# A change to a kernel

A Trainium2 kernel in Tile. Each change is traced through the code before it is run; then its result is given, and at the end why.

## The inputs

From the reference program:

~~~python
D_MODEL = 1024
BATCH = 1
SEQ = 1024
DEPTH = 1
CHUNK = 64
D_MIX = D_MODEL
CONV_WIDTH = D_MIX // 2
CONV_GROUPS = 8
CONV_K = 3
HGRN_WIDTH = D_MIX - CONV_WIDTH
HGRN_HEADS = 4
HGRN_DK = HGRN_WIDTH // HGRN_HEADS
HGRN_DV = HGRN_WIDTH // HGRN_HEADS
N_PROJ_SLOTS = 7
PROJ_WIDTH = 3 * CONV_WIDTH + 4 * HGRN_WIDTH
MEM_LEN = 256
XATTN_HEADS = 4
XATTN_HEAD_DIM = D_MODEL // XATTN_HEADS
N_GROUPS = 4
EXPERTS_PER_GROUP = 4
N_EXPERTS = N_GROUPS * EXPERTS_PER_GROUP
TOPK_IN_GROUP = 2
D_EXPERT = D_MODEL // 2
EPS = 1e-6
kernel_name = "hymba_conv_hgrn2_xattn_hiermoe_block"
_drawn_inputs = setup_inputs
def setup_inputs(seed: int = 0) -> dict:
    key = jax.random.key(seed)
    ks = jax.random.split(key, 24)
    f32 = jnp.float32
    def nrm(k, shape, scale):
        return jax.random.normal(k, shape, f32) * scale
    def gain(k, shape):
        return 1.0 + 0.02 * jax.random.normal(k, shape, f32)
    return {
        "x": jax.random.normal(ks[0], (BATCH, SEQ, D_MODEL), f32),
        "mem": jax.random.normal(ks[1], (BATCH, MEM_LEN, D_MODEL), f32),
        "mix_norm": gain(ks[2], (DEPTH, D_MODEL)),
        "w_in": nrm(ks[3], (DEPTH, D_MODEL, PROJ_WIDTH), D_MODEL ** -0.5),
        "conv_w": nrm(ks[4], (DEPTH, CONV_K, CONV_WIDTH), CONV_K ** -0.5),
        "hgrn_lb": jax.random.normal(ks[5], (DEPTH + 1, HGRN_WIDTH), f32),
        "hgrn_norm": gain(ks[6], (DEPTH, HGRN_WIDTH)),
        "w_out": nrm(ks[7], (DEPTH, D_MIX, D_MODEL), D_MIX ** -0.5),
        "xattn_norm": gain(ks[8], (DEPTH, D_MODEL)),
        "mem_norm": gain(ks[9], (DEPTH, D_MODEL)),
        "w_q": nrm(ks[10], (DEPTH, D_MODEL, D_MODEL), D_MODEL ** -0.5),
        "w_kv": nrm(ks[11], (DEPTH, D_MODEL, 2 * D_MODEL), D_MODEL ** -0.5),
        "w_o": nrm(ks[12], (DEPTH, D_MODEL, D_MODEL), D_MODEL ** -0.5),
        "ffn_norm": gain(ks[13], (DEPTH, D_MODEL)),
        "w_group": nrm(ks[14], (DEPTH, D_MODEL, N_GROUPS), D_MODEL ** -0.5),
        "b_group": nrm(ks[15], (DEPTH, N_GROUPS), 0.01),
        "w_expert": nrm(ks[16], (DEPTH, D_MODEL, N_EXPERTS), D_MODEL ** -0.5),
        "b_expert": nrm(ks[17], (DEPTH, N_EXPERTS), 0.01),
        "w_gate": nrm(ks[18], (DEPTH, N_EXPERTS, D_MODEL, D_EXPERT), D_MODEL ** -0.5),
        "w_up": nrm(ks[19], (DEPTH, N_EXPERTS, D_MODEL, D_EXPERT), D_MODEL ** -0.5),
        "w_down": nrm(ks[20], (DEPTH, N_EXPERTS, D_EXPERT, D_MODEL), D_EXPERT ** -0.5),
        "final_norm": gain(ks[21], (D_MODEL,)),
    }
def setup_inputs(seed=0):
    import zlib
    import numpy as np
    out = dict(_drawn_inputs(seed))
    spreads = {}
    factors = {'hgrn_norm': 3.512,
     'xattn_norm': 7.599,
     'mem_norm': 8.0,
     'ffn_norm': 2.733,
     'b_group': 64.0,
     'b_expert': 24.082,
     'final_norm': 7.539}
    for name, (base, spread) in spreads.items():
        noise = np.random.default_rng([zlib.crc32(name.encode()), seed]).standard_normal(out[name].shape)
        drawn = base * np.exp(spread * noise) if base else spread * noise
        out[name] = __import__('jax').numpy.asarray(drawn.astype(out[name].dtype))
    for name, factor in factors.items():
        out[name] = (out[name] * factor).astype(out[name].dtype)
    return out
~~~

## The kernel

This version passes the check below. Parts that the changes do not touch are left out, as marked.

~~~python
from collections import deque
from contextlib import ExitStack
import concourse.bass as bass
import concourse.tile as tile
from concourse import mybir
from concourse._compat import with_exitstack
F32 = mybir.dt.float32
F32R = mybir.dt.float32r
BF16 = mybir.dt.bfloat16
I32 = mybir.dt.int32
U32 = mybir.dt.uint32
U8 = mybir.dt.uint8
AF = mybir.ActivationFunctionType
ALU = mybir.AluOpType
AX = mybir.AxisListType
PE = mybir.EngineType.PE
ACT = mybir.EngineType.Activation
DVE = mybir.EngineType.DVE
PSUM = bass.MemoryType.PSUM
POOL = mybir.EngineType.Pool
DRAM = bass.MemoryType.DRAM
P = 128
T = 1024
D = 1024
NT = T // P
ND = D // P
HALF = 512
M = 256
NH = 4
NE = 16
DE = 512
EPS = 1e-6
N_SLOTS = 48
STEP = 1.5 * 2.0 ** 30
RAW = 8
ORDER = [4 * g + j for j in range(4) for g in range(4)]
LEVELS = (1, 2, 4, 8, 16, 32, 64)
ALIGNED = 16
NM = 4
B32 = 32
V_MIX, V_XAT, V_MEM, V_FFN, V_CONV, V_LB, V_HN = 0, 8, 16, 24, 32, 44, 52
V_N = 56
C_BASE = 3 * P
C_PCOL = C_BASE + NE
C_BLANK = C_PCOL + NT
C_BIAS = C_BLANK + 1
C_NEVER = C_BIAS + 24
C_WR = C_NEVER + NT * 8
C_N = C_WR + ND * 24
MODES = "ABABABAB"
START = 12
FILL = 2
LAG = 2
class Slots:
    def __init__(self, pool, prefix, n, shape):
        self.pool, self.prefix, self.shape = pool, prefix, list(shape)
        self.free = deque(range(n))
        self.held = {}
    def get(self, dt=F32, shape=None):
        i = self.free.popleft()
        t = self.pool.tile(list(shape or self.shape), dt, tag=f"{self.prefix}{i}", bufs=1, name=f"{self.prefix}{i}")
        self.held[id(t)] = (i, t)
        return t
    def put(self, *tiles):
        for t in tiles:
            self.free.append(self.held.pop(id(t))[0])
    def left(self):
        return len(self.free)
@with_exitstack
def block_kernel(ctx: ExitStack, tc: tile.TileContext, A):
    nc = tc.nc
    act, dve, pool, pe, sp = nc.scalar, nc.vector, nc.gpsimd, nc.tensor, nc.sync
    HS = [slice(0, HALF), slice(HALF, T)]
    cut = lambda i: slice(i * P, (i + 1) * P)
    const = ctx.enter_context(tc.tile_pool(name="const", bufs=1))
    small = ctx.enter_context(tc.tile_pool(name="small", bufs=2))
    slots = Slots(ctx.enter_context(tc.tile_pool(name="slots", bufs=1)), "s", N_SLOTS, (P, T))
    banks = Slots(ctx.enter_context(tc.tile_pool(name="banks", bufs=1, space=PSUM)), "b", 8, (P, HALF))
    half = Slots(ctx.enter_context(tc.tile_pool(name="half", bufs=1)), "h", 3, (P, HALF))
    dram = ctx.enter_context(tc.tile_pool(name="dram", bufs=1, space=DRAM))
    now = [0.0]
    sides = []
    def spent(ns):
        now[0] += ns
    def side(gen, wait=0.0):
        s = [now[0] + wait, gen]
        sides.append(s)
        return s
    def step(s):
        try:
            gap = next(s[1])
            s[0] = now[0] + gap
            return True
        except StopIteration:
            sides.remove(s)
            return False
    def advance(ns):
        spent(ns)
        for s in list(sides):
            if s in sides and now[0] >= s[0]:
                step(s)
    def finish(s):
        while s in sides:
            step(s)
    ident = const.tile([P, P], F32, name="ident")
    vecs = const.tile([P, V_N], F32, name="vecs")
    ones = const.tile([P, P], F32, name="ones")
    warm = const.tile([P, 1], F32, name="warm")
    mhalf = const.tile([P, 8], F32, name="mhalf")
    tri_b = const.tile([P, P], BF16, name="tri_b")
    ones_b = const.tile([P, P], BF16, name="ones_b")
    base_b = const.tile([P, NE], BF16, name="base_b")
# ... lines 113 to 117 left out
    def busy(ps, n, after=None):
        for i in range(n):
            pe.matmul(ps[:, i % 2 * M:(i % 2 + 1) * M], ones_b if after is None else after, ones.bitcast(BF16),
                      start=True, stop=True)
    NX = T + P
    y_dram = dram.tile([8, P, T], F32, name="y_dram")
    h3d = dram.tile([NX, D], F32, name="h3d")
    acd = dram.tile([NX, D], F32, name="acd")
    def split_hi(hi, src, scale=None):
        if scale is None:
            act.copy(hi, src)
        else:
            act.activation(hi, src, AF.Copy, scale=scale)
    def split_lo(hi, lo, src, scale=None, eng=None):
        if scale is None:
            (eng or dve).tensor_tensor(lo, src, hi.bitcast(F32), op=ALU.subtract)
        else:
            dve.scalar_tensor_tensor(lo, src, scale, hi.bitcast(F32), op0=ALU.mult, op1=ALU.subtract)
    def split(hi, lo, src, scale=None):
        split_hi(hi, src, scale)
        split_lo(hi, lo, src, scale)
    def rstd_cols(out, ss, n):
        w = ss.shape[1]
        pool.tensor_scalar(out, ss, 1.0 / n, EPS, op0=ALU.mult, op1=ALU.add)
        pool.tensor_tensor(out, out, mhalf[:, 0:w], op=ALU.pow)
    class Stream:
        def __init__(self):
            self.jobs, self.flying, self.ready, self.half = deque(), deque(), {}, None
            self.limit, self.reserve, self.clock, self.depth, self.whole = 3, 0, 0.0, 2, False
            self.n, self.pooled, self.raw = 0, (), None
        def add(self, key, src, scale=None):
            self.jobs.append((key, src, scale))
        def load(self):
            while self.jobs and len(self.flying) < self.depth and (self.raw or self.raw is None and slots.left() > self.reserve):
                key, src, scale = self.jobs.popleft()
                w = slots.get() if self.raw is None else self.raw.popleft()
                sp.dma_start(w, src)
                self.clock = max(self.clock, now[0] + 2000.0) + 1500.0
                self.flying.append((key, w, scale, self.clock))
        def high(self):
            key, w, scale, _ = self.flying.popleft()
            hi, lo = slots.get(F32R), slots.get(F32R)
            split_hi(hi, w, scale)
            self.half = (key, w, scale, hi, lo)
        def low(self):
            key, w, scale, hi, lo = self.half
            self.half = None
            self.n += 1
            split_lo(hi, lo, w, scale, pool if self.n % 12 in self.pooled else dve)
            self.spare(w)
            self.ready[key] = (hi, lo)
            self.load()
        def spare(self, *ws):
            if self.raw is None:
                slots.put(*ws)
            else:
                self.raw.extend(ws)
        def run(self):
            while True:
                self.load()
                if self.half:
                    self.low()
                    yield 0.0
                elif (self.flying and (self.whole or now[0] >= self.flying[0][3]) and len(self.ready) < self.limit
                        and slots.left() >= 2 + self.reserve):
                    self.high()
                    if self.whole:
                        self.low()
                        yield 0.0
                    else:
                        yield 1200.0
                else:
                    yield 0.0
        def get(self, key):
            while key not in self.ready:
                self.load()
                if not self.half:
                    self.high()
                self.low()
            return self.ready[key]
        def drop(self, key):
            slots.put(*self.ready.pop(key))
    W = Stream()
    side(W.run())
    def products(ps, lh, ll, rh, rl, first, last):
        pe.matmul(ps, lh, rh, start=first, stop=False)
        pe.matmul(ps, lh, rl, start=False, stop=False)
        pe.matmul(ps, ll, rh, start=False, stop=last)
    def transposes(src, half):
        pt = banks.get()
        for c in range(4):
            pe.transpose(pt[:, cut(c)], src[:, cut(half * 4 + c)], ident)
        spent(440)
        return pt
    CB, CC, CX, HQ, HF, HI, HG = 0, 4, 8, 12, 16, 20, 24
    SEQ = [CC, CX, CB]
# ... lines 214 to 217 left out
    xh, xl = [None] * ND, [None] * ND
    def load_x(k):
        xr = slots.get()
        for hs in HS:
            sp.dma_start(xr[:, hs], A["xT"][:, k, hs])
        xh[k], xl[k] = slots.get(F32R), slots.get(F32R)
        return xr
    def split_x(k, xr):
        for hs in HS:
            split(xh[k][:, hs], xl[k][:, hs], xr[:, hs], vecs[:, V_MIX + k:V_MIX + k + 1])
        slots.put(xr)
# ... lines 229 to 234 left out
    def load_w0(c):
        for i in SEQ[:2]:
            sp.dma_start(w0[i][0][:, c], A["w_in"][i][:, c])
    def split_w0(c):
        for i in SEQ[:2]:
            w, hi, lo = w0[i]
            split(hi[:, c], lo[:, c], w[:, c])
    x0 = load_x(0)
    for c in pieces[0:2]:
        load_w0(c)
    xs = [load_x(1)]
# ... lines 246 to 262 left out
    tri, iota, steps = (cst[:, cut(i)] for i in range(3))
    base, pcol, blank = cst[:, C_BASE:C_PCOL], cst[:, C_PCOL:C_BLANK], cst[:, C_BLANK:C_BIAS]
# ... lines 265 to 269 left out
    eye = const.tile([P, B32], F32, name="eye")
    ssx = const.tile([P, NT], F32, name="ssx")
    rx = const.tile([P, NT], F32, name="rx")
    rbc = slots.get()
    lb = const.tile([P, 4], F32, name="lb")
    oml = const.tile([P, 4], F32, name="oml")
# ... lines 276 to 279 left out
    def begin():
        mx = small.tile([P, 4], F32, name="mx")
        e0 = small.tile([P, 4], F32, name="e0")
        e1 = small.tile([P, 4], F32, name="e1")
# ... lines 284 to 328 left out
    def proj_mm(ps, i, k, hf):
        wh, wl = W.ready[("in", i)]
        products(ps, wh[:, cut(k)], wl[:, cut(k)], xh[k][:, HS[hf]], xl[k][:, HS[hf]], k == 0, k == ND - 1)
# ... lines 332 to 386 left out
        def gates():
            act.activation(f, z, AF.Sigmoid)
            yield 1300.0
            act.activation(k, z, AF.Sigmoid, scale=-1.0)
            slots.put(z)
            dve.tensor_scalar(f, f, oml[:, c], lb[:, c], op0=ALU.mult, op1=ALU.add)
            yield 1300.0
            dve.tensor_scalar(k, k, oml[:, c], None, op0=ALU.mult)
# ... lines 395 to 400 left out
        def silu():
            act.activation(sg, gg, AF.Sigmoid)
            yield 1300.0
            dve.tensor_tensor(gg, gg, sg, op=ALU.mult)
            slots.put(sg)
# ... lines 406 to 410 left out
    def hgrn(h, f, k, q, vt, gg):
# ... lines 412 to 482 left out
        S = slots.get()
# ... lines 484 to 500 left out
        on = slots.get()
        sso = small.tile([P, NT], F32, tag="sso", name="sso")
        ro = small.tile([P, NT], F32, tag="ro", name="ro")
# ... lines 504 to 561 left out
        gu = [("gu", e, k) for k in range(ND)]
# ... lines 563 to 568 left out
    def memory():
        ms = [slots.get() for _ in range(2)]
        mr = [slots.get() for _ in range(2)]
        ssm = small.tile([P, 2], F32, name="ssm")
        rm = small.tile([P, 2], F32, name="rm")
        rmb = const.tile([P, M], F32, name="rmb")
        dg = const.tile([P, M], F32, name="dg")
# ... lines 576 to 613 left out
    def kv_part(i, e, lo):
        key = (i, e // 4, lo)
        if key not in kvt:
            kvt[key] = slots.get(F32R)
        return kvt[key][:, (e % 4) * M:(e % 4 + 1) * M]
    for i in range(16):
        wh, wl = W.get(("kv", i))
# ... lines 621 to 623 left out
        ps = banks.get()
# ... lines 625 to 635 left out
    ss2 = const.tile([P, NT], F32, name="ss2")
    r2 = const.tile([P, NT], F32, name="r2")
    for t in range(NT):
        pool.dma_start(x1[t], A["x"][cut(t), :])
    ys = [W.get(("y", j)) for j in range(8)]
    def transposed(src, out, kill=False):
        hi, lo = slots.get(F32R), slots.get(F32R)
        out.append((hi, lo))
        for hf in range(2):
            pt = transposes(src, hf)
            if hf == 1 and kill:
                slots.put(src)
            split_hi(hi[:, HS[hf]], pt)
            yield 600.0
            split_lo(hi[:, HS[hf]], lo[:, HS[hf]], pt)
            banks.put(pt)
            yield 600.0
# ... lines 653 to 698 left out
    for key in list(kvt):
        if key[0] == 0:
            slots.put(kvt.pop(key))
    def rows_times(x, wh, wl, then):
        hi, lo = x
        for n in range(2):
            ps = banks.get()
            for k in range(8):
                products(ps, hi[:, cut(k)], lo[:, cut(k)], wh[k][:, HS[n]], wl[k][:, HS[n]], k == 0, k == 7)
                advance(648)
            then(n, ps)
            banks.put(ps)
        slots.put(hi, lo)
    prob = []
    def softmax(t):
        r = r2[:, t:t + 1]
        mx = small.tile([P, 4], F32, tag="smx", name="mx")
        sm = small.tile([P, 4], F32, tag="ssm_", name="sm")
        pb = slots.get()
        prob.append(pb)
        def then(n, ps):
            m2 = mx[:, 2 * n:2 * n + 2]
            dve.tensor_reduce(m2, ps.rearrange("p (h m) -> p h m", h=2), axis=AX.X, op=ALU.max)
            dve.tensor_scalar(m2, m2, r, -1.0, op0=ALU.mult, op1=ALU.mult)
            for h in range(2 * n, 2 * n + 2):
                act.activation(pb[:, h * M:(h + 1) * M], ps[:, (h % 2) * M:(h % 2 + 1) * M], AF.Exp,
                               scale=r, bias=mx[:, h:h + 1], accum_out=sm[:, h:h + 1])
            s2 = sm[:, 2 * n:2 * n + 2]
            dve.reciprocal(s2, s2)
            for h in range(2 * n, 2 * n + 2):
                dve.tensor_scalar(pb[:, h * M:(h + 1) * M], pb[:, h * M:(h + 1) * M], sm[:, h:h + 1], None,
                                  op0=ALU.mult)
# ... lines 731 to 766 left out
    two = const.tile([P, 1], I32, name="two")
    bits = const.tile([P, NE], F32, name="bits")
    for e in range(NE):
        pool.memset(bits[:, e:e + 1], 2.0 ** e)
    more = const.tile([P, 1], I32, name="more")
    idf = const.tile([P, P], F32, name="idf")
    idi = const.tile([P, P], I32, name="idi")
    wts = const.tile([P, P], F32, name="wts")
    pid, pwt = banks.get(), banks.get()
    sel = []
    def route(t, x2, gap):
        tt = lambda name, shape, dt=F32: small.tile([P] + list(shape), dt, tag="rt_" + name, bufs=2, name=name)
# ... lines 779 to 781 left out
        def logits(ks):
            for k in ks:
                for b in range(0, P, B32):
                    pe.matmul(pl[b:b + B32, 0:24], xT[:, k * P + b:k * P + b + B32], wr[:, k, :],
                              start=(k == 0), stop=(k == ND - 1))
            spent(100 * len(ks))
# ... lines 788 to 811 left out
        def largest(name, v):
            m, i = tt("m" + name, [8]), tt("i" + name, [8], U32)
            dve.max(m, v)
            dve.max_index(i, m, v)
            return m, i
# ... lines 817 to 832 left out
        me, ie = largest("e", el)
        oh = tt("oh", [2, 4])
        dve.tensor_tensor(oh, iota[:, None, 0:4].to_broadcast([P, 2, 4]),
                          ie[:, 0:2, None].to_broadcast([P, 2, 4]), op=ALU.is_equal)
        O = const.tile([P, 2, 4, 4], BF16, name=f"sel{t}")
        dve.tensor_tensor(O, ohg[:, None, :, None].to_broadcast([P, 2, 4, 4]),
                          oh[:, :, None, :].to_broadcast([P, 2, 4, 4]), op=ALU.mult)
        sel.append(O.rearrange("p j g e -> p j (g e)"))
        yield gap
        pk_ = banks.get()
        pe.matmul(pk_[:, 0:NE], ones_b, base_b, start=True, stop=False)
        for u in range(t):
            for j in range(2):
                pe.matmul(pk_[:, 0:NE], ones_b, sel[u][:, j], start=False, stop=False)
        for j in range(2):
            pe.matmul(pk_[:, 0:NE], tri_b, sel[t][:, j], start=False, stop=(j == 1))
        spent(60 * t)
        rk = tt("rk", [2, NE])
        dve.tensor_tensor(rk, sel[t], pk_[:, None, 0:NE].to_broadcast([P, 2, NE]), op=ALU.mult)
        banks.put(pk_)
        rr, up, lo, row = (tt(n, [2]) for n in ("rr", "up", "lo", "row"))
        dve.tensor_reduce(rr, rk, axis=AX.X, op=ALU.add)
        dve.tensor_scalar(up, rr, 0.5 - P / 2, STEP, op0=ALU.add, op1=ALU.add)
        dve.scalar_tensor_tensor(lo, up, STEP, rr, op0=ALU.subtract, op1=ALU.subtract)
        dve.tensor_scalar(up, up, STEP, None, op0=ALU.subtract)
        dve.tensor_scalar(row, lo, pcol[:, t:t + 1], None, op0=ALU.add)
        yield gap
        ov = slots.get(F32R, (P, 2, 4, P))
        for j in range(2):
            dve.tensor_scalar(ov[:, j, 0], iota, lo[:, j:j + 1], 0.0, op0=ALU.add, op1=ALU.is_equal)
            dve.tensor_scalar(ov[:, j, 1], steps, up[:, j:j + 1], row[:, j:j + 1], op0=ALU.is_equal, op1=ALU.mult)
        yield gap
        for j in range(2):
            pe.matmul(pid[:, 0:P], ov[:, j, 0], ov[:, j, 1], start=(t == 0 and j == 0),
                      stop=(t == NT - 1 and j == 1))
        spent(220)
        if t == NT - 1:
            dve.tensor_scalar(idi, pid[:, 0:P], blank, None, op0=ALU.add)
            pc = banks.get()
            for u in range(NT):
                for j in range(2):
                    pe.matmul(pc[:, 0:NE], ones_b, sel[u][:, j], start=(u + j == 0), stop=(u + j == NT))
            cf = tt("cf", [NE])
            cw = tt("cw", [1])
            mc = tt("mc", [1])
            dve.tensor_reduce(mc, pc[:, 0:NE], axis=AX.X, op=ALU.max)
            dve.tensor_scalar(more, mc, float(2 * P), None, op0=ALU.is_gt)
            dve.scalar_tensor_tensor(cf, pc[:, 0:NE], float(P), bits, op0=ALU.is_gt, op1=ALU.mult)
            dve.tensor_reduce(cw, cf, axis=AX.X, op=ALU.add)
            dve.tensor_copy(two, cw)
            banks.put(pc)
            dve.tensor_scalar(idf, pid[:, 0:P], blank, None, op0=ALU.add)
        yield gap
        pool.dma_start(acd[cut(t), :], x2)
        slots.put(x2)
        ng, n1, sg, x2_, dn = (tt(n, [1]) for n in ("ng", "n1", "sg", "x2", "dn"))
        eg = tt("eg", [4])
        w2, wh, wl = tt("w2", [2]), tt("wh", [2], F32R), tt("wl", [2], F32R)
        dve.tensor_scalar(ng, mg[:, 0:1], -1.0, None, op0=ALU.mult)
        dve.tensor_scalar(n1, me[:, 0:1], -1.0, None, op0=ALU.mult)
# ... lines 893 to 896 left out
        dve.tensor_tensor(w2[:, 1:2], w2[:, 0:1], x2_, op=ALU.mult)
        split(wh, wl, w2)
        yield gap
        for j in range(2):
            for a, w in enumerate((wh, wl)):
                dve.tensor_scalar(ov[:, j, 2 + a], steps, up[:, j:j + 1], w[:, j:j + 1].bitcast(F32),
                                  op0=ALU.is_equal, op1=ALU.mult)
        yield gap
        for j in range(2):
            pe.matmul(pwt[:, 0:2 * P], ov[:, j, 0], ov[:, j, 2:4], start=(t == 0 and j == 0),
                      stop=(t == NT - 1 and j == 1))
        slots.put(ov)
        if t == NT - 1:
            act.copy(wts, pwt[:, 0:P])
            dve.tensor_tensor(wts, wts, pwt[:, P:2 * P], op=ALU.add)
    rs, rl = deque(), []
    W.limit, W.reserve = 99, 8
    for t in range(NT):
        x = xts.popleft()
        s = side(transposed(prob[t + 1], xts, kill=True), 1500.0) if t + 1 < NT else None
        def then(n, ps, t=t):
            dve.tensor_tensor(x1[t][:, HS[n]], ps, x1[t][:, HS[n]], op=ALU.add)
            if t == NT - 1 and n == 0:
                rl.append(route(t, x1[t], 0.0))
                next(rl[0])
        rows_times(x, vh, vl, then)
        if s is not None:
            finish(s)
        if t + 1 < NT:
            rs.append(side(route(t, x1[t], 1500.0), 1300.0))
        if len(rs) > 2 or t == NT - 2:
            finish(rs.popleft())
    for r in rs:
# ... lines 930 to 935 left out
    W.limit, W.reserve, W.depth = 0, 0, 4
    def slot(e, i):
        return idi[:, e * 8 + i:e * 8 + i + 1], wts[:, e * 8 + i:e * 8 + i + 1]
    xg = [slots.get() for _ in range(2)]
    og = [slots.get() for _ in range(2)]
    x0_bufs = deque([slots.get(F32R) for _ in range(2)] for _ in range(2))
    x1_buf = [slots.get(F32R) for _ in range(2)]
    hid = [slots.get(F32R) for _ in range(2)]
    gu_banks = [banks.get() for _ in range(4)]
    dn_banks = [banks.get() for _ in range(2)]
    turn_banks = [banks.get() for _ in range(2)]
    out_banks = dn_banks, gu_banks[2:4]
    for t in xg:
        pool.memset(t, 0.0)
    def gather(ix, to):
        rows = bass.IndirectOffsetOnAxis(ap=ix, axis=0)
        pool.indirect_dma_start(out=to, out_offset=None, in_=h3d, in_offset=rows,
                                bounds_check=T - 1, oob_is_err=False)
    def turned(i, x, src=None):
        src = src or xg[i]
        ops = []
        for h, pt in enumerate(turn_banks):
            for c in range(4):
                pe.transpose(pt[:, cut(c)], src[:, cut(4 * h + c)], ident)
            ops += [lambda h=h, pt=pt: split_hi(x[0][:, HS[h]], pt),
                    lambda h=h, pt=pt: split_lo(x[0][:, HS[h]], x[1][:, HS[h]], pt)]
        return ops
    def gate_up(i, x, w, k):
        xh, xl = (x_[:, cut(k)] for x_ in x)
        wh, wl = w
        for lh, r, first, last in ((xh, wh, k == 0, False), (xh, wl, False, False), (xl, wh, False, k == ND - 1)):
            for n in range(2):
                pe.matmul(gu_banks[2 * i + n], lh, r[:, HS[n]], start=first, stop=last)
    def hidden(i):
        act.activation(hrow[i], gu_banks[2 * i], AF.Silu)
        dve.tensor_tensor(hrow[i], hrow[i], gu_banks[2 * i + 1], op=ALU.mult)
    def over(i):
        pt = turn_banks[i]
        for c in range(4):
            pe.transpose(pt[:, cut(c)], hrow[i][:, cut(c)], ident)
        split_hi(hid[i][:, HS[0]], pt)
        split_lo(hid[i][:, HS[0]], hid[i][:, HS[1]], pt)
    def down(i, w, k):
        hh, hl = hid[i][:, cut(k)], hid[i][:, cut(4 + k)]
        wh, wl = w
        for lh, r, first, last in ((hh, wh, k == 0, False), (hh, wl, False, False), (hl, wh, False, k == 3)):
            for n in range(2):
                pe.matmul(out_banks[i][n], lh, r[:, HS[n]], start=first, stop=last)
    def weighted(i, wcol):
        for n in range(2):
            act.activation(og[i][:, HS[n]], out_banks[i][n], AF.Copy, scale=wcol)
    def add_rows(i, ix):
        rows = bass.IndirectOffsetOnAxis(ap=ix, axis=0)
        pool.indirect_dma_start(out=acd, in_=og[i], in_offset=None, compute_op=ALU.add, out_offset=rows,
                                bounds_check=T - 1, oob_is_err=False)
    def run(ops):
        for f in ops:
            f()
    def second(e):
        return tc.If((flags & (1 << e)) > 0, preferred_fallthrough_block=True)
    hrow = [half.get() for _ in range(2)]
    routed = half.get(BF16, (P, P))
    act.copy(routed, idf)
    act.activation(warm, routed[:, 0:1], AF.Silu)
    for b in gu_banks:
        busy(b, 2 * FILL, routed)
    half.put(routed)
    def others():
        vm = nc.values_load(more[0:1, 0:1], min_val=0, max_val=1)
        with tc.If(vm > 0):
            with tc.For_i(0, NE, 1) as e:
                def weights(name, k):
                    hi, lo = slots.get(F32R), slots.get(F32R)
                    w = slots.get()
                    sp.dma_start(w, A[name][bass.ds(e, 1), k].rearrange("o p f -> (o p) f"))
                    split(hi, lo, w)
                    slots.put(w, hi, lo)
                    return hi, lo
                with tc.For_i(2, NT, 2) as t:
                    ix, wc = [], []
                    xs = [x0_bufs[0], x1_buf]
                    for i in range(2):
                        ix.append(small.tile([P, 1], I32, tag=f"ix{i}", name="ix"))
                        wc.append(small.tile([P, 1], F32, tag=f"wc{i}", name="wc"))
                        dve.tensor_copy(ix[i], idi[:, bass.ds(e * 8 + t + i, 1)])
                        dve.tensor_copy(wc[i], wts[:, bass.ds(e * 8 + t + i, 1)])
                        gather(ix[i], og[i])
                        run(turned(i, xs[i], src=og[i]))
                    for k in range(ND):
                        w = weights("w_gu", k)
                        for i in range(2):
                            gate_up(i, xs[i], w, k)
                    for i in range(2):
                        hidden(i)
                        over(i)
                    for i in range(2):
                        for k in range(4):
                            down(i, weights("w_dn", k), k)
                        weighted(i, wc[i])
                        add_rows(i, ix[i])
    def fetch(e, i):
        gather(slot(e, i)[0], xg[i])
    for i in range(2):
        fetch(ORDER[0], i)
    others()
    class Weights:
        def __init__(self, jobs, flying, ready, n_raw):
            self.jobs, self.ready = jobs, ready
            self.flying = deque((key, w) for key, w, _, _ in flying)
            self.raw = deque()
            self.want = n_raw - len(self.flying)
            self.pair = deque()
            while self.want:
                self.raw.append(slots.free.popleft())
                self.want -= 1
            while slots.free:
                self.pair.append(slots.free.popleft())
        def place(self, free, dt):
            i = free.popleft()
            t = slots.pool.tile(list(slots.shape), dt, tag=f"s{i}", bufs=1, name=f"s{i}")
            slots.held[id(t)] = (i, t)
            return t
        def put(self, free, *tiles):
            for t in tiles:
                free.append(slots.held.pop(id(t))[0])
        def load(self):
            while self.jobs and self.raw:
                key, src, _ = self.jobs.popleft()
                w = self.place(self.raw, F32)
                sp.dma_start(w, src)
                self.flying.append((key, w))
        def split(self, n):
            while n > 0 and self.flying and len(self.pair) >= 2:
                key, w = self.flying.popleft()
                hi, lo = self.place(self.pair, F32R), self.place(self.pair, F32R)
                split(hi, lo, w)
                self.put(self.raw, w)
                self.ready[key] = (hi, lo)
                self.load()
                n -= 1
        def get(self, key):
            while key not in self.ready:
                assert self.flying and len(self.pair) >= 2, key
                self.split(1)
            return self.ready[key]
        def drop(self, key):
            self.put(self.pair, *self.ready.pop(key))
    with tc.manual_schedule():
        flags = nc.values_load(two[0:1, 0:1], engines=(PE, ACT, DVE), min_val=0, max_val=(1 << NE) - 1)
        X = Weights(W.jobs, W.flying, W.ready, RAW)
        X.load()
        x0 = x0_bufs[0]
        for i, x in enumerate((x0, x1_buf)):
            run(turned(i, x))
        for i in range(2):
            fetch(ORDER[1], i)
        pool.memset(og[1], 0.0)
        for s, e in enumerate(ORDER[:-1]):
            p = ORDER[s - 1] if s else None
            nx = ORDER[s + 1]
            for k in range(ND):
                gate_up(0, x0, X.get(("gu", e, k)), k)
                X.split(1)
            hidden(0)
            ws = [X.get(("gu", e, k)) for k in range(ND)]
            with second(e):
                for k in range(ND):
                    gate_up(1, x1_buf, ws[k], k)
                hidden(1)
            for k in range(ND):
                X.drop(("gu", e, k))
            if nx is not None:
                x0 = x0_bufs[(s + 1) % 2]
                ops = turned(0, x0)
                if s + 2 < NE:
                    fetch(ORDER[s + 2], 0)
                run(ops)
            X.split(2)
            if p is not None:
                wd = [X.get(("dn", p, k)) for k in range(4)]
                for k in range(4):
                    down(0, wd[k], k)
                X.split(1)
                weighted(0, slot(p, 0)[1])
                add_rows(0, slot(p, 0)[0])
            over(0)
            X.split(1)
            if p is not None:
                with second(p):
                    for k in range(4):
                        down(1, wd[k], k)
                    weighted(1, slot(p, 1)[1])
                add_rows(1, slot(p, 1)[0])
                for k in range(4):
                    X.drop(("dn", p, k))
            X.split(1)
            with second(e):
                over(1)
            if nx is not None:
                with second(nx):
                    run(turned(1, x1_buf))
                if s + 2 < NE:
                    fetch(ORDER[s + 2], 1)
        p, LAST = ORDER[-2:]
        wd = [X.get(("dn", p, k)) for k in range(4)]
        for k in range(4):
            down(0, wd[k], k)
        X.split(1)
        weighted(0, slot(p, 0)[1])
        add_rows(0, slot(p, 0)[0])
        with second(p):
            for k in range(4):
                down(1, wd[k], k)
            weighted(1, slot(p, 1)[1])
        add_rows(1, slot(p, 1)[0])
        for k in range(4):
            X.drop(("dn", p, k))
        slots.put(*xg, *x0_bufs[NE % 2])
        fn, row = slots.get(), slots.get()
        oh = slots.get(F32R), slots.get(F32R)
        pool.iota(row, pattern=[[1, T]], base=0, channel_multiplier=0, allow_small_or_imprecise_dtypes=True)
        pool.dma_start(fn, A["final_norm"])
        for k in range(ND):
            gate_up(0, x0, X.get(("gu", LAST, k)), k)
            X.split(2)
        hidden(0)
        ws = [X.get(("gu", LAST, k)) for k in range(ND)]
        with second(LAST):
            for k in range(ND):
                gate_up(1, x1_buf, ws[k], k)
            hidden(1)
        for k in range(ND):
            X.drop(("gu", LAST, k))
        assert not X.jobs
        X.split(4)
        wd = [X.get(("dn", LAST, k)) for k in range(4)]
        acc = [X.place(X.raw, F32) for _ in range(NT)]
        for t in range(NT):
            sp.dma_start(acc[t], acd[cut(t), :])
        over(0)
        with second(LAST):
            over(1)
        slots.put(*x0)
        slots.put(*x1_buf)
        ogs = [[slots.get(F32R) for _ in range(2)] for _ in range(2)]
        for i in range(2):
            dve.tensor_scalar(oh[i], row, idf[:, LAST * 8 + i:LAST * 8 + i + 1], None, op0=ALU.is_equal)
        def parts(i):
            for n in range(2):
                split(ogs[i][0][:, HS[n]], ogs[i][1][:, HS[n]], out_banks[i][n], slot(LAST, i)[1])
        with second(LAST):
            for k in range(4):
                down(1, wd[k], k)
            parts(1)
        for k in range(4):
            down(0, wd[k], k)
        parts(0)
        for k in range(4):
            X.drop(("dn", LAST, k))
        slots.free.extend(X.pair)
        slots.put(*og, *hid)
        banks.put(*gu_banks, *dn_banks, *turn_banks)
    ssf = const.tile([P, 2 * NT], F32, name="ssf")
    rf = const.tile([P, NT], F32, name="rf")
    pss, jk = {}, {}
    def placed(t):
        jk[t] = slots.get()
        pss[t] = [banks.get() for _ in range(2)]
        for n, ps in enumerate(pss[t]):
            pe.matmul(ps, oh[0][:, cut(t)], ogs[0][0][:, HS[n]], start=True, stop=False)
        with second(LAST):
            for n, ps in enumerate(pss[t]):
                for o in ogs[1]:
                    pe.matmul(ps, oh[1][:, cut(t)], o[:, HS[n]], start=False, stop=False)
        for n, ps in enumerate(pss[t]):
            pe.matmul(ps, oh[0][:, cut(t)], ogs[0][1][:, HS[n]], start=False, stop=MODES[t] != "B")
            if MODES[t] == "B":
                pe.matmul(ps, ident, acc[t][:, HS[n]], start=False, stop=True)
    def added(t):
        if MODES[t] != "B":
            for n, ps in enumerate(pss[t]):
                dve.tensor_tensor(acc[t][:, HS[n]], ps, acc[t][:, HS[n]], op=ALU.add)
    def summed(t):
        r, s2 = rf[:, t:t + 1], [ssf[:, 2 * t + n:2 * t + n + 1] for n in range(2)]
        if MODES[t] == "B":
            for n, ps in enumerate(pss[t]):
                act.activation(jk[t][:, HS[n]], ps, AF.Square, scale=1.0 / 32.0, accum_out=s2[n])
            pool.tensor_scalar(r, s2[0], s2[1], EPS, op0=ALU.add, op1=ALU.add)
        else:
            act.activation(jk[t], acc[t], AF.Square, scale=1.0 / 32.0, accum_out=s2[0])
            pool.tensor_scalar(r, s2[0], EPS, None, op0=ALU.add)
        pool.tensor_tensor(r, r, mhalf[:, 0:1], op=ALU.pow)
        slots.put(jk[t])
    def scaled(t):
        r = rf[:, t:t + 1]
        if MODES[t] == "A":
            dve.scalar_tensor_tensor(acc[t], acc[t], r, fn, op0=ALU.mult, op1=ALU.mult)
        elif MODES[t] == "B":
            for n, ps in enumerate(pss[t]):
                dve.scalar_tensor_tensor(acc[t][:, HS[n]], ps, r, fn[:, HS[n]], op0=ALU.mult, op1=ALU.mult)
        else:
            act.activation(acc[t], acc[t], AF.Copy, scale=r)
            pool.tensor_tensor(acc[t], acc[t], fn, op=ALU.mult)
        banks.put(*pss[t])
        sp.dma_start(A["out"][cut(t), :], acc[t])
    with tc.manual_schedule():
        for t in range(NT + LAG):
            if t < NT:
# ... lines 1244 to 1248 left out
def layout(inputs):
    import numpy as np
    I = {k: np.asarray(v) for k, v in inputs.items()}
    c = np.ascontiguousarray
    f = np.float32
    x = I["x"][0]
    A = {"x": c(x), "xT": c(x.T.reshape(ND, P, T).transpose(1, 0, 2))}
# ... lines 1256 to 1262 left out
    A["w_kv"] = c(I["w_kv"][0].reshape(ND, P, 16, P).transpose(2, 1, 0, 3).reshape(16, P, T))
    A["w_out"] = c(I["w_out"][0].reshape(4, 2, P, 2, HALF).transpose(3, 0, 2, 1, 4).reshape(2, 4, P, T))
    A["w_qT"] = c(I["w_q"][0].T.reshape(8, P, D))
    A["w_o"] = c(I["w_o"][0].reshape(8, P, D))
    gu = [I[n][0].reshape(NE, ND, P, DE) for n in ("w_gate", "w_up")]
# ... lines 1268 to 1271 left out
    rows = lambda v: np.broadcast_to(np.asarray(v, f), (P, len(v)))
    first = np.zeros((P, NE), f)
    first[0] = np.arange(NE) * T
# ... lines 1275 to 1278 left out
        np.arange(P, dtype=f)[:, None] + np.arange(NT, dtype=f) * P - T,
# ... lines 1280 to 1291 left out
def kernel(**inputs):
# ... lines 1293 to 1297 left out
    A = {}
    feed = {}
    for name, a in arrays.items():
        feed[f"in_{name}_dram"] = a
        A[name] = nc.dram_tensor(f"in_{name}_dram", a.shape, mybir.dt.from_np(a.dtype), kind="ExternalInput").ap()
    A["out"] = nc.dram_tensor("out_0_dram", (T, D), F32, kind="ExternalOutput").ap()
# ... lines 1304 to 1308 left out
~~~

## The check

Each version is built for the chip and then run in the instruction-level simulator with its race detector on. The run must end, and the outputs must be finite and agree with the reference within bounds. A version can fail by a data race, a semaphore race, a deadlock, NaN or inf, wrong values, a read of memory that it has not written, or a refusal by the build. The simulator fills memory that was never written with NaN and refuses most reads of bytes that still belong to an earlier tile. Tile gives a tile its slot at its first write; tiles of one tag take their slots in the order in which the code first writes them, while other ready work may be reordered; a deadlock over slots is found when the kernel is built.

## Change 1, to the kernel above

~~~diff
--- before.py
+++ after.py
@@ -32,11 +32,12 @@
 EPS = 1e-6
 N_SLOTS = 48
 STEP = 1.5 * 2.0 ** 30
-RAW = 8
+RAW = 9
 ORDER = [4 * g + j for j in range(4) for g in range(4)]
 LEVELS = (1, 2, 4, 8, 16, 32, 64)
 ALIGNED = 16
 NM = 4
+R2 = P // 2
 B32 = 32
 V_MIX, V_XAT, V_MEM, V_FFN, V_CONV, V_LB, V_HN = 0, 8, 16, 24, 32, 44, 52
 V_N = 56
@@ -876,7 +877,7 @@
             cw = tt("cw", [1])
             mc = tt("mc", [1])
             dve.tensor_reduce(mc, pc[:, 0:NE], axis=AX.X, op=ALU.max)
-            dve.tensor_scalar(more, mc, float(2 * P), None, op0=ALU.is_gt)
+            dve.tensor_scalar(more, mc, float(P + R2), None, op0=ALU.is_gt)
             dve.scalar_tensor_tensor(cf, pc[:, 0:NE], float(P), bits, op0=ALU.is_gt, op1=ALU.mult)
             dve.tensor_reduce(cw, cf, axis=AX.X, op=ALU.add)
             dve.tensor_copy(two, cw)
@@ -939,20 +940,19 @@
     xg = [slots.get() for _ in range(2)]
     og = [slots.get() for _ in range(2)]
     x0_bufs = deque([slots.get(F32R) for _ in range(2)] for _ in range(2))
-    x1_buf = [slots.get(F32R) for _ in range(2)]
-    hid = [slots.get(F32R) for _ in range(2)]
+    xp, hp = slots.get(F32R), slots.get(F32R, (P, HALF))
+    hid = slots.get(F32R)
     gu_banks = [banks.get() for _ in range(4)]
     dn_banks = [banks.get() for _ in range(2)]
     turn_banks = [banks.get() for _ in range(2)]
-    out_banks = dn_banks, gu_banks[2:4]
+    gu1_banks = gu_banks[2:4]
     for t in xg:
         pool.memset(t, 0.0)
     def gather(ix, to):
         rows = bass.IndirectOffsetOnAxis(ap=ix, axis=0)
         pool.indirect_dma_start(out=to, out_offset=None, in_=h3d, in_offset=rows,
                                 bounds_check=T - 1, oob_is_err=False)
-    def turned(i, x, src=None):
-        src = src or xg[i]
+    def turned(x, src):
         ops = []
         for h, pt in enumerate(turn_banks):
             for c in range(4):
@@ -960,33 +960,64 @@
             ops += [lambda h=h, pt=pt: split_hi(x[0][:, HS[h]], pt),
                     lambda h=h, pt=pt: split_lo(x[0][:, HS[h]], x[1][:, HS[h]], pt)]
         return ops
-    def gate_up(i, x, w, k):
-        xh, xl = (x_[:, cut(k)] for x_ in x)
-        wh, wl = w
-        for lh, r, first, last in ((xh, wh, k == 0, False), (xh, wl, False, False), (xl, wh, False, k == ND - 1)):
+    def six(ps, lhs, w, first, last):
+        (lh, ll), (wh, wl) = lhs, w
+        for l, r, a, b in ((lh, wh, first, False), (lh, wl, False, False), (ll, wh, False, last)):
             for n in range(2):
-                pe.matmul(gu_banks[2 * i + n], lh, r[:, HS[n]], start=first, stop=last)
-    def hidden(i):
-        act.activation(hrow[i], gu_banks[2 * i], AF.Silu)
-        dve.tensor_tensor(hrow[i], hrow[i], gu_banks[2 * i + 1], op=ALU.mult)
-    def over(i):
-        pt = turn_banks[i]
+                pe.matmul(ps[n], l, r[:, HS[n]], start=a, stop=b)
+    def gate_up(x, w, k):
+        six(gu_banks[0:2], [x_[:, cut(k)] for x_ in x], w, k == 0, k == ND - 1)
+    def hidden():
+        act.activation(hrow[0], gu_banks[0], AF.Silu)
+        dve.tensor_tensor(hrow[0], hrow[0], gu_banks[1], op=ALU.mult)
+    def over():
+        pt = turn_banks[0]
         for c in range(4):
-            pe.transpose(pt[:, cut(c)], hrow[i][:, cut(c)], ident)
-        split_hi(hid[i][:, HS[0]], pt)
-        split_lo(hid[i][:, HS[0]], hid[i][:, HS[1]], pt)
-    def down(i, w, k):
-        hh, hl = hid[i][:, cut(k)], hid[i][:, cut(4 + k)]
-        wh, wl = w
-        for lh, r, first, last in ((hh, wh, k == 0, False), (hh, wl, False, False), (hl, wh, False, k == 3)):
+            pe.transpose(pt[:, cut(c)], hrow[0][:, cut(c)], ident)
+        split_hi(hid[:, HS[0]], pt)
+        split_lo(hid[:, HS[0]], hid[:, HS[1]], pt)
+    def down(w, k):
+        six(dn_banks, (hid[:, cut(k)], hid[:, cut(4 + k)]), w, k == 0, k == 3)
+    def weighted(wcol):
+        for n in range(2):
+            act.activation(og[0][:, HS[n]], dn_banks[n], AF.Copy, scale=wcol)
+    LO, UP = slice(0, R2), slice(R2, P)
+    def parts2(to, pt):
+        to, pt = to.rearrange("p (c w r) -> p c w r", w=2, r=R2), pt.rearrange("p (c r) -> p c r", r=R2)
+        act.copy(to[:, :, 0], pt)
+        dve.tensor_tensor(to[:, :, 1], pt, to[:, :, 0].bitcast(F32), op=ALU.subtract)
+    def four(ps, l, w, first, last):
+        for i, r in enumerate(w):
             for n in range(2):
-                pe.matmul(out_banks[i][n], lh, r[:, HS[n]], start=first, stop=last)
-    def weighted(i, wcol):
+                pe.matmul(ps[n], l, r[:, HS[n]], start=first and i == 0, stop=last and i == 1)
+    def turned2():
+        pt = turn_banks[0]
+        for c in range(ND):
+            pe.transpose(pt[:, c * R2:(c + 1) * R2], xg[1][LO, cut(c)], ident[LO, LO])
+        parts2(xp, pt)
+    def gate_up2(w, k):
+        four(gu1_banks, xp[:, cut(k)], w, k == 0, k == ND - 1)
+    def summed2(to, ps):
+        act.copy(up2[UP], ps[UP])
+        dve.tensor_tensor(to, ps[LO], up2[UP], op=ALU.add)
+    def hidden2(wcol):
+        summed2(hrow[1][LO], gu1_banks[0])
+        act.activation(hrow[1][LO], hrow[1][LO], AF.Silu)
+        summed2(up2[LO], gu1_banks[1])
+        dve.scalar_tensor_tensor(hrow[1][LO], up2[LO], wcol[LO], hrow[1][LO], op0=ALU.mult, op1=ALU.mult)
+    def over2():
+        pt = turn_banks[1]
+        for c in range(4):
+            pe.transpose(pt[:, c * R2:(c + 1) * R2], hrow[1][LO, cut(c)], ident[LO, LO])
+        parts2(hp, pt[:, 0:4 * R2])
+    def down2(w, k):
+        four(gu1_banks, hp[:, cut(k)], w, k == 0, k == 3)
+    def rows2(to):
         for n in range(2):
-            act.activation(og[i][:, HS[n]], out_banks[i][n], AF.Copy, scale=wcol)
-    def add_rows(i, ix):
+            summed2(to[LO, HS[n]], gu1_banks[n])
+    def add_rows(ix, src):
         rows = bass.IndirectOffsetOnAxis(ap=ix, axis=0)
-        pool.indirect_dma_start(out=acd, in_=og[i], in_offset=None, compute_op=ALU.add, out_offset=rows,
+        pool.indirect_dma_start(out=acd, in_=src, in_offset=None, compute_op=ALU.add, out_offset=rows,
                                 bounds_check=T - 1, oob_is_err=False)
     def run(ops):
         for f in ops:
@@ -1000,9 +1031,13 @@
     for b in gu_banks:
         busy(b, 2 * FILL, routed)
     half.put(routed)
+    up2 = half.get()
     def others():
         vm = nc.values_load(more[0:1, 0:1], min_val=0, max_val=1)
         with tc.If(vm > 0):
+            idm = slots.get(I32, (P, P))
+            dve.tensor_copy(idm, idi)
+            pool.iota(idm.rearrange("p (e c) -> p e c", c=NT)[LO, :, 1], pattern=[[0, NE]], base=T, channel_multiplier=1)
             with tc.For_i(0, NE, 1) as e:
                 def weights(name, k):
                     hi, lo = slots.get(F32R), slots.get(F32R)
@@ -1011,30 +1046,24 @@
                     split(hi, lo, w)
                     slots.put(w, hi, lo)
                     return hi, lo
-                with tc.For_i(2, NT, 2) as t:
-                    ix, wc = [], []
-                    xs = [x0_bufs[0], x1_buf]
-                    for i in range(2):
-                        ix.append(small.tile([P, 1], I32, tag=f"ix{i}", name="ix"))
-                        wc.append(small.tile([P, 1], F32, tag=f"wc{i}", name="wc"))
-                        dve.tensor_copy(ix[i], idi[:, bass.ds(e * 8 + t + i, 1)])
-                        dve.tensor_copy(wc[i], wts[:, bass.ds(e * 8 + t + i, 1)])
-                        gather(ix[i], og[i])
-                        run(turned(i, xs[i], src=og[i]))
+                with tc.For_i(1, NT, 1) as t:
+                    ix = small.tile([P, 1], I32, tag="ix", name="ix")
+                    wc = small.tile([P, 1], F32, tag="wc", name="wc")
+                    dve.tensor_copy(ix, idm[:, bass.ds(e * 8 + t, 1)])
+                    dve.tensor_copy(wc, wts[:, bass.ds(e * 8 + t, 1)])
+                    gather(ix, og[0])
+                    run(turned(x0_bufs[0], og[0]))
                     for k in range(ND):
-                        w = weights("w_gu", k)
-                        for i in range(2):
-                            gate_up(i, xs[i], w, k)
-                    for i in range(2):
-                        hidden(i)
-                        over(i)
-                    for i in range(2):
-                        for k in range(4):
-                            down(i, weights("w_dn", k), k)
-                        weighted(i, wc[i])
-                        add_rows(i, ix[i])
+                        gate_up(x0_bufs[0], weights("w_gu", k), k)
+                    hidden()
+                    over()
+                    for k in range(4):
+                        down(weights("w_dn", k), k)
+                    weighted(wc)
+                    add_rows(ix, og[0])
+            slots.put(idm)
     def fetch(e, i):
-        gather(slot(e, i)[0], xg[i])
+        gather(slot(e, i)[0][LO] if i else slot(e, i)[0], xg[i][LO] if i else xg[i])
     for i in range(2):
         fetch(ORDER[0], i)
     others()
@@ -1085,69 +1114,67 @@
         X = Weights(W.jobs, W.flying, W.ready, RAW)
         X.load()
         x0 = x0_bufs[0]
-        for i, x in enumerate((x0, x1_buf)):
-            run(turned(i, x))
+        run(turned(x0, xg[0]))
+        with second(ORDER[0]):
+            turned2()
         for i in range(2):
             fetch(ORDER[1], i)
-        pool.memset(og[1], 0.0)
+        pool.memset(og[1][LO], 0.0)
         for s, e in enumerate(ORDER[:-1]):
             p = ORDER[s - 1] if s else None
             nx = ORDER[s + 1]
             for k in range(ND):
-                gate_up(0, x0, X.get(("gu", e, k)), k)
+                gate_up(x0, X.get(("gu", e, k)), k)
                 X.split(1)
-            hidden(0)
+            hidden()
             ws = [X.get(("gu", e, k)) for k in range(ND)]
             with second(e):
                 for k in range(ND):
-                    gate_up(1, x1_buf, ws[k], k)
-                hidden(1)
+                    gate_up2(ws[k], k)
+                hidden2(slot(e, 1)[1])
             for k in range(ND):
                 X.drop(("gu", e, k))
-            if nx is not None:
-                x0 = x0_bufs[(s + 1) % 2]
-                ops = turned(0, x0)
-                if s + 2 < NE:
-                    fetch(ORDER[s + 2], 0)
-                run(ops)
+            x0 = x0_bufs[(s + 1) % 2]
+            ops = turned(x0, xg[0])
+            if s + 2 < NE:
+                fetch(ORDER[s + 2], 0)
+            run(ops)
             X.split(2)
             if p is not None:
                 wd = [X.get(("dn", p, k)) for k in range(4)]
                 for k in range(4):
-                    down(0, wd[k], k)
+                    down(wd[k], k)
                 X.split(1)
-                weighted(0, slot(p, 0)[1])
-                add_rows(0, slot(p, 0)[0])
-            over(0)
-            X.split(1)
+                weighted(slot(p, 0)[1])
+                add_rows(slot(p, 0)[0], og[0])
+            over()
+            X.split(2)
             if p is not None:
                 with second(p):
                     for k in range(4):
-                        down(1, wd[k], k)
-                    weighted(1, slot(p, 1)[1])
-                add_rows(1, slot(p, 1)[0])
+                        down2(wd[k], k)
+                    rows2(og[1])
+                add_rows(slot(p, 1)[0][LO], og[1][LO])
                 for k in range(4):
                     X.drop(("dn", p, k))
-            X.split(1)
             with second(e):
-                over(1)
-            if nx is not None:
-                with second(nx):
-                    run(turned(1, x1_buf))
-                if s + 2 < NE:
-                    fetch(ORDER[s + 2], 1)
+                over2()
+            with second(nx):
+                turned2()
+            if s + 2 < NE:
+                fetch(ORDER[s + 2], 1)
         p, LAST = ORDER[-2:]
         wd = [X.get(("dn", p, k)) for k in range(4)]
         for k in range(4):
-            down(0, wd[k], k)
+            down(wd[k], k)
         X.split(1)
-        weighted(0, slot(p, 0)[1])
-        add_rows(0, slot(p, 0)[0])
+        weighted(slot(p, 0)[1])
+        add_rows(slot(p, 0)[0], og[0])
         with second(p):
             for k in range(4):
-                down(1, wd[k], k)
-            weighted(1, slot(p, 1)[1])
-        add_rows(1, slot(p, 1)[0])
+                down2(wd[k], k)
+            rows2(og[1])
+        add_rows(slot(p, 1)[0][LO], og[1][LO])
         for k in range(4):
             X.drop(("dn", p, k))
         slots.put(*xg, *x0_bufs[NE % 2])
@@ -1156,14 +1183,14 @@
         pool.iota(row, pattern=[[1, T]], base=0, channel_multiplier=0, allow_small_or_imprecise_dtypes=True)
         pool.dma_start(fn, A["final_norm"])
         for k in range(ND):
-            gate_up(0, x0, X.get(("gu", LAST, k)), k)
+            gate_up(x0, X.get(("gu", LAST, k)), k)
             X.split(2)
-        hidden(0)
+        hidden()
         ws = [X.get(("gu", LAST, k)) for k in range(ND)]
         with second(LAST):
             for k in range(ND):
-                gate_up(1, x1_buf, ws[k], k)
-            hidden(1)
+                gate_up2(ws[k], k)
+            hidden2(slot(LAST, 1)[1])
         for k in range(ND):
             X.drop(("gu", LAST, k))
         assert not X.jobs
@@ -1172,28 +1199,27 @@
         acc = [X.place(X.raw, F32) for _ in range(NT)]
         for t in range(NT):
             sp.dma_start(acc[t], acd[cut(t), :])
-        over(0)
+        over()
         with second(LAST):
-            over(1)
-        slots.put(*x0)
-        slots.put(*x1_buf)
+            over2()
+        slots.put(*x0, xp)
+        slots.free.extend(X.raw)
         ogs = [[slots.get(F32R) for _ in range(2)] for _ in range(2)]
         for i in range(2):
             dve.tensor_scalar(oh[i], row, idf[:, LAST * 8 + i:LAST * 8 + i + 1], None, op0=ALU.is_equal)
-        def parts(i):
-            for n in range(2):
-                split(ogs[i][0][:, HS[n]], ogs[i][1][:, HS[n]], out_banks[i][n], slot(LAST, i)[1])
         with second(LAST):
             for k in range(4):
-                down(1, wd[k], k)
-            parts(1)
+                down2(wd[k], k)
+            rows2(og[1])
+            split(ogs[1][0][LO], ogs[1][1][LO], og[1][LO])
         for k in range(4):
-            down(0, wd[k], k)
-        parts(0)
+            down(wd[k], k)
+        for n in range(2):
+            split(ogs[0][0][:, HS[n]], ogs[0][1][:, HS[n]], dn_banks[n], slot(LAST, 0)[1])
         for k in range(4):
             X.drop(("dn", LAST, k))
         slots.free.extend(X.pair)
-        slots.put(*og, *hid)
+        slots.put(*og, hid, hp)
         banks.put(*gu_banks, *dn_banks, *turn_banks)
     ssf = const.tile([P, 2 * NT], F32, name="ssf")
     rf = const.tile([P, NT], F32, name="rf")
@@ -1206,7 +1232,7 @@
         with second(LAST):
             for n, ps in enumerate(pss[t]):
                 for o in ogs[1]:
-                    pe.matmul(ps, oh[1][:, cut(t)], o[:, HS[n]], start=False, stop=False)
+                    pe.matmul(ps, oh[1][LO, cut(t)], o[LO, HS[n]], start=False, stop=False)
         for n, ps in enumerate(pss[t]):
             pe.matmul(ps, oh[0][:, cut(t)], ogs[0][1][:, HS[n]], start=False, stop=MODES[t] != "B")
             if MODES[t] == "B":
~~~

### Trace

1. Hunks, in order.
 - `RAW = 9`, `R2 = 64`: nine raw slots, half-height second tile.
 - `more` now tests a count above 192, not 256.
 - Slots: `x1_buf` (2) and `hid` (2) become `xp`, `hp`, `hid` (3); `gu1_banks = gu_banks[2:4]`.
 - New helpers: `six` for the first tile; `four`, `parts2`, `turned2`, `gate_up2`, `summed2`, `hidden2`, `over2`, `down2`, `rows2` for the second, on partitions 0-63 and 64-127.
 - `up2` takes the half slot of `routed`.
 - `others`: `idm` with column 1 blanked on `LO`, loop `For_i(1, NT, 1)`, only `og[0]` and `x0_bufs[0]`.
 - Main loop: `fetch`, `add_rows` on `LO` for i=1; `X.split` regrouped.
 - Tail: `ogs` built from `x0`, `xp` and one leftover raw slot; `placed` contracts over `LO`.

2. Slot count. Persistent holders were 2+2+4+2+2 = 12 and are now 2+2+4+1+1+1 = 11. If the other holders are gone, 37 remain: 9 raw and 28 pair slots, against 36 = 8 + 28 earlier. Fourteen pairs stay, so eight gate-up and four down weights (12 pairs) still fit. Bytes do not grow: the tags exist and `hp` is smaller than a slot.

3. The regrouped `X.split(2)` before the drop of the previous down weights: `split` stops on `len(self.pair) >= 2`, so it merely does less if pairs are short. The assertion in `get` faces the same 14 pairs. The exact job order is partly left out; no new shortage is visible.

4. Tail slots. `slots.put(*xg, *x0_bufs[NE % 2])` frees 4; `fn, row, oh` take 4. At s=14, `x0 = x0_bufs[15 % 2]`, so the freed pair is index 0, already consumed. `acc` takes 8 of 9 raw slots once flying is empty. Then `slots.put(*x0, xp)` gives 3 and `slots.free.extend(X.raw)` gives 1: exactly the 4 that `ogs` takes. The leftover index is not returned twice, since only `X.pair` follows.

5. Shapes of `turned2`. Each transpose takes [64,128] to [128,64]; eight fill columns 0-511 of `turn_banks[0]`, one bank. `parts2` views `xp` as (8,2,64) and `pt` as (8,64). Then `xp[:, cut(k)]` is 64 high columns followed by 64 low columns. For `hp`, 4×64 = 256 columns against (4,2,64) = 512. Both agree.

6. Arithmetic of `four`. Rows 0-63 hold high·(wh+wl), rows 64-127 low·(wh+wl). Each bank gets `start` at k=0, i=0 and `stop` at the last k, i=1. A single accumulation group per bank is open, so no `first_mm` clears another group. `summed2` adds both halves, giving the former three products plus low·low.

7. Is `dve.tensor_tensor(to, ps[LO], up2[UP])` legal? It has one PSUM input at partition 0 and one SBUF input at 64. The Trainium skill's PSUM page limits a VectorE instruction to one PSUM tensor input, and its VectorE page warns of two SBUF tensor inputs in different quadrants. There is one of each here, so neither rule bites. The following `scalar_tensor_tensor` has both SBUF inputs and its scalar starting at 0.

8. Order in `hidden2`. `up2[UP]` is written by ACT, read by DVE, then rewritten for the second bank while DVE may still read: a WAR that Tile tracks, `up2` being one named tile. `up2[LO]` is written by the second sum before its use. The routing weight is folded in here, so `rows2` needs no scale; the last expert also goes through `hidden2(slot(LAST, 1)[1])`, so its later `split` without scale is right.

9. Loop trips. s=0: `gate_up2` reads `xp` written under `second(ORDER[0])`, the same flag. s=1: `hidden2(e)` empties `gu1_banks` before `down2(p)` refills them; `hp` still holds p until `over2(e)`. s=14: `turned2` writes `xp` for LAST, and the epilogue runs `down2` for p from `hp` before LAST's `over2`. The flags of writer and reader match at each point.

10. Unwritten upper halves? `og[1][UP]`, `ogs[1][UP]` and `hrow[1][UP]` are not written on the main path. Their readers, `add_rows(..., og[1][LO])`, the `[LO]` split, `hrow[1][LO, cut(c)]` and `o[LO, HS[n]]`, use only 0-63. `og[1][LO]` has its memset before the first conditional skip. `xg[1]` has a full memset, so skipped gather rows are finite.

11. Among the first writes inside an `If` are `xp`, `hp`, `up2`, `hrow[1]`. Does a conditional first write break placement? `ogs[1]` in the starting kernel is likewise first written under `second(LAST)` and read later under another `second(LAST)`, so such placement is exercised; matching flags close the data side.

12. Correctness above 192. Main covers rows 0-191. In `others`, t=1 reads `idm` whose `LO` entries become T+p, at least T, outside `bounds_check=T - 1`; rows 64-127 are gathered and added. The iota writes a [64,16] view with stride 8, after the copy on the same tile. `others` peaks at 12 held slots with `idm`, as earlier.

13. Suspicion inside `others`: `gather(ix, og[0])` skips every `LO` row at t=1, yet `turned(x0_bufs[0], og[0])` transposes all 128 rows. No printed line writes `og[0]` earlier; only `xg` has a memset. If this path executes on the check's inputs, partitions 0-63 of `og[0]` are left as they were at t=1, a NaN failure if those bytes are not finite. The former code had the same gap for short chunks, behind the threshold of 256.

14. Does `more` become 1? It needs an expert with over 192 tokens. There are 1024·2 assignments over 16 experts, mean 128. `ffn_norm` near 2.73 gives logits a spread near 2.7, while group biases spread about 0.64 and expert biases about 0.24. A favoured group gets perhaps 300 to 350 tokens, its favoured expert somewhat over half: about 160 to 195. The threshold is probably not crossed, but closely. The numbers are not on the page, and part of route is left out.

15. Weighing. The main path closes throughout; the riskiest new access there is `up2[UP]` added across halves, closed by the tracked `act.copy(up2[UP], ps[UP])` and by having one SBUF input. The remaining doubt is conditional: `others` reading `og[0][LO]` rows that the gather skips, if a count passes 192. That is possible rather than certain, so a pass is forecast, with NaN as the main alternative.

Verdict before the run: it passes the check (chance of passing: 66 in 100).

### Result

The version passed the check. It also gave the right result on a Trainium2 chip.

## Why change 1 passed

A near version deadlocked:

~~~text
DeadlockException: Deadlock detected!
Tile s40_7737 (needed by I-7738, InstDMACopy from kernel.py::1046) is waiting for a slot of tag 's40' (without tag= or offset=, a tile's tag is its name) of pool 'slots' (bufs=1); all of that tag's slots are held by s40_7617.
If the tiles on a line above must be live at the same time, raise bufs= for their tag or give some of them another tag.
  line 1330, in kernel: with tile.TileContext(nc) as tc:
~~~

From that version to this one:

~~~diff
--- before.py
+++ after.py
@@ -1039,5 +1039,4 @@
             dve.tensor_copy(idm, idi)
             pool.iota(idm.rearrange("p (e c) -> p e c", c=NT)[LO, :, 1], pattern=[[0, NE]], base=T, channel_multiplier=1)
-            slots.put(idm)
             with tc.For_i(0, NE, 1) as e:
                 def weights(name, k):
@@ -1063,4 +1062,5 @@
                     weighted(wc)
                     add_rows(ix, og[0])
+            slots.put(idm)
     def fetch(e, i):
         gather(slot(e, i)[0][LO] if i else slot(e, i)[0], xg[i][LO] if i else xg[i])
~~~

The tightest place is the life of `idm`. It is written before the loops, by a copy and an iota, and read on every trip by `dve.tensor_copy(ix, idm[:, bass.ds(e * 8 + t, 1)])`. `Slots.put` appends the index to `free`, and `get` pops from the other end, with `bufs=1` per tag. Inside the loop each `weights` call takes three slots and returns them, so the free indices rotate and any index already in `free` can come round.

The near version called `slots.put(idm)` before `with tc.For_i(0, NE, 1) as e:`. Its message has a DMA's tile waiting for tag `s40`, held by `s40_7617`. The message gives the waiter's line, 1046; counted from the second diff's header, which puts `dve.tensor_copy(idm, idi)` at 1039, that is `sp.dma_start(w, ...)`, so the waiter is `w`. The message does not name the variable behind the holder; it is `idm`, the one tile written before the loop and put back while the loop still reads it, and moving that `put` alone removes the deadlock. A tile written before the loop and read on every trip cannot be released until the loop ends, while the DMA that needs its slot is inside the loop, so neither can go first. That is found at build; no program results.

Here `slots.put(idm)` follows the loops, so no `get` inside them can pop that index. The rule comes from the code of `Slots` and the message. On the main path, flags and `[LO]` ranges match between writers and readers.

The trace in hindsight. Steps 4 to 11 carried the pass, but the tightest place, where `slots.put(idm)` stands, was not examined. Step 12 names `idm` only for its values and a count.

Step 12 is false: "`others` peaks at 12 held slots with `idm`". The 11 buffers and `idm` make 12, and `weights` holds three more, so at least 15 before what `W` still holds; the old kernel had 12 + 3, so only the equality stands.

Step 14's "160 to 195" is a guess, with part of route left out. Step 13's gap in `og[0]` stands in the passing version's code too; the result does not show whether `others` ran, so that doubt stays open. The pass settles the main-path slot counts and operand legality in the build and on the chip.

To carry over. When a change adds a tile from a hand-kept free list that is written before a `For_i` and read inside it, check that its `put` stands after the loop, because a `get` inside the loop may otherwise take the same tag while the tile is still held.
